# A change to a kernel

A Trainium2 kernel in raw Bass. Each change is traced through the code before it is run; then its result is given, and at the end why.

## The inputs

From the reference program:

~~~python
D_MODEL = 1024
BATCH = 1
SEQ = 512
DEPTH = 2
N_MIXERS = 2
N_MLA_LAYERS = (DEPTH + N_MIXERS - 1) // N_MIXERS
N_RNN_LAYERS = DEPTH // N_MIXERS
N_HEADS = 16
Q_LORA = 384
KV_LORA = 256
QK_NOPE = 64
QK_ROPE = 32
QK_HEAD = QK_NOPE + QK_ROPE
V_HEAD = 64
ROPE_THETA = 10000.0
Q_BLOCK = 128
D_RNN = D_MODEL
RNN_BLOCKS = 4
RNN_BW = D_RNN // RNN_BLOCKS
CONV_W = 4
LRU_C = 8.0
N_EXPERTS = 32
N_GROUPS = 8
EXPERTS_PER_GROUP = N_EXPERTS // N_GROUPS
TOP_K = 2
D_EXPERT = 512
MOE_BLOCK = 128
EPS = 1e-6
kernel_name = "hybrid_mla_rglru_grouped_moe_adaln"
~~~

The reference program's inputs, by name, type and shape:

~~~text
x: float32 [1, 512, 1024]
c: float32 [1, 1024]
positions: int32 [1, 512]
norm_mix: float32 [2, 1024]
norm_ffn: float32 [2, 1024]
w_ada: float32 [2, 1024, 6144]
b_ada: float32 [2, 6144]
mla_w_in: float32 [1, 1024, 672]
mla_q_a_norm: float32 [1, 384]
mla_kv_a_norm: float32 [1, 256]
mla_w_q_b: float32 [1, 384, 1536]
mla_w_kv_b: float32 [1, 256, 2048]
mla_q_norm: float32 [1, 96]
mla_k_norm: float32 [1, 96]
mla_w_o: float32 [1, 1024, 1024]
rnn_w_in: float32 [1, 1024, 2048]
rnn_conv_w: float32 [1, 4, 1024]
rnn_conv_b: float32 [1, 1024]
rnn_lam_f: float32 [1, 1024]
rnn_w_rf: float32 [1, 4, 256, 256]
rnn_b_rf: float32 [1, 1024]
rnn_w_if: float32 [1, 4, 256, 256]
rnn_b_if: float32 [1, 1024]
rnn_lam_b: float32 [1, 1024]
rnn_w_rb: float32 [1, 4, 256, 256]
rnn_b_rb: float32 [1, 1024]
rnn_w_ib: float32 [1, 4, 256, 256]
rnn_b_ib: float32 [1, 1024]
rnn_w_o: float32 [1, 1024, 1024]
w_router: float32 [1024, 32]
router_bias: float32 [32]
moe_w_gu: float32 [2, 32, 1024, 1024]
moe_w_dn: float32 [2, 32, 512, 1024]
~~~

## The kernel

This version passes the check below. Parts that the changes do not touch are left out, as marked.

~~~python
from contextlib import ExitStack
import numpy as np
import concourse.bass as bass
from concourse import mybir
P = 128
F32 = mybir.dt.float32
I32 = mybir.dt.int32
ALU = mybir.AluOpType
ACT = mybir.ActivationFunctionType
AX = mybir.AxisListType
D = 1024
SEQ = 512
KT = D // P
TT = SEQ // P
HALF = 512
H = 16
QL, KVL, ROPE, NOPE, VH = 384, 256, 32, 64, 64
QK = NOPE + ROPE
LAT = QL + KVL + ROPE
RH = ROPE // 2
NE, NG, EPG = 32, 8, 4
FE = 512
FT = FE // P
# ... lines 24 to 56 left out
VROW = {}
# ... lines 58 to 65 left out
STAGES = {}
OWNER = []
def _stage(name, owners):
    STAGES[name] = len(OWNER)
    OWNER.extend(owners)
_stage("setup", "DDD")
_stage("cols0", "DD")
_stage("norm0", "AD" * 4)
_stage("lat", "AD" * 4)
_stage("latT", "ADADA")
_stage("q", "A" * 12)
# ... lines 77 to 83 stand in the diff
_stage("logits0", "A")
_stage("ada1b", "A")
_stage("rank0", "DD")
_stage("ada1g", "AAAA")
_stage("slots0", "DD")
_stage("norm2", "AD" * 4)
_stage("xb0", "DD")
for _b in range(NBLK):
    _stage(f"gate_r{_b}", "AA")
    if _b < NBLK - 1:
        _stage(f"xb{_b + 1}", "DD")
    _stage(f"rg{_b}", "A" * 8)
_stage("proj1", "D" * 8)
_stage("norm3", "AD" * 4)
_stage("logits1", "A")
_stage("rank1", "DD")
_stage("slots1", "DD")
# ... lines 101 to 103 left out
def trunk(nc, x, c, positions, norm_mix, norm_ffn, w_ada, b_ada, mla_w_in, mla_q_a_norm, mla_kv_a_norm,
# ... lines 105 to 108 left out
    with ctx:
        def sb(name, shape, dt=F32):
            return ctx.enter_context(nc.sbuf_tensor(name, shape, dt))
        def sem(name):
            return ctx.enter_context(nc.semaphore(name))
        ps = ctx.enter_context(nc.psum_tensor("ps", [P, 8, HALF], F32))
        ring_gu0 = sb("ring_gu0", [P, KT * D])
        ring_dn0 = sb("ring_dn0", [P, FT * D])
        ring_dn1 = sb("ring_dn1", [P, FT * D])
        ring_gu1 = sb("ring_gu1", [P, KT * D])
        ring_gu = (ring_gu0, ring_gu1)
        ring_dn = (ring_dn0, ring_dn1)
        arena = sb("arena", [P, 18944])
        x_tok = sb("x_tok", [P, TT, D])
        gate_bc = sb("gate_bc", [P, 2, D])
        ident = sb("ident", [P, P])
        ones = sb("ones", [P, P])
        before = sb("before", [P, P])
        pick = sb("pick", [2, 2, P])
        gate_bias = ring_dn0[0:2, 3072:3072 + D]
# ... lines 129 to 142 left out
        ropeg = sb("ropeg", [P, 2, ROPE])
# ... lines 144 to 168 left out
        xn_dram = nc.dram_tensor("xn_dram", [SEQ, D], F32)
        ys_dram = nc.dram_tensor("ys_dram", [4 * SEQ, HALF], F32)
        xn_dram, ys_dram = xn_dram.ap(), ys_dram.ap()
        def view(t, off, *dims):
            n = 1
            for d in dims:
                n *= d
            v = t[:, off:off + n]
            if len(dims) == 2:
                v = v.rearrange("p (a b) -> p a b", a=dims[0])
            elif len(dims) == 3:
                v = v.rearrange("p (a b c) -> p a b c", a=dims[0], b=dims[1])
            assert len(dims) < 4
            return v
        hT = view(arena, 0, KT, SEQ)
        w_in = view(arena, 4096, KT, LAT)
        w_qb = view(arena, 9728, 3, H * QK)
        q_tok = view(arena, 0, TT, H, QK)
        kv_tok = view(arena, 6144, TT, H, NOPE + VH)
        latT = view(arena, 14336, 5, SEQ)
# ... lines 189 to 203 stand in the diff
        mla_small = sb("mla_small", [P, 576])
        trig = arena[:, 17408:17408 + 5 * TT * RH].rearrange("p (n i j) -> p n i j", n=5, i=TT)
        inv_freq = view(mla_small, 0, RH)
        pos_f = view(mla_small, 16, TT)
        table = view(mla_small, 20, 8, TT * RH)
# ... lines 209 to 216 stand in the diff
        mla_big = sb("mla_big", [P, 2 * TT * H + 2 * TT * ROPE])
        rq = view(mla_big, 0, TT, H)
        rk = view(mla_big, TT * H, TT, H)
        k_pe = view(mla_big, 2 * TT * H, TT, ROPE)
        k_pe_raw = view(mla_big, 2 * TT * H + TT * ROPE, TT, ROPE)
# ... lines 222 to 228 stand in the diff
        w_gt = view(arena, 6144, KT, 2 * P)
        w_rg = view(arena, 8192, 8, 2 * P)
        xn_rnn = view(arena, 10240, TT, D)
        pad = SEQ + 3
        xb_pad = view(arena, 10240, 2, pad)
        xc_ = [view(ring_gu0, n * 2 * SEQ, 2, SEQ) for n in range(2)]
        gate_ = [view(ring_gu0, (2 + n) * 2 * SEQ, 2, SEQ) for n in range(2)]
        gtmp = view(arena, 13320, 2, SEQ)
        r_s = view(arena, 14344, 4, SEQ)
        i_s = view(arena, 16392, 4, SEQ)
        t_s = view(ring_dn0, 0, 4, SEQ)
        rc_s = view(ring_dn0, 2048, 4, SEQ)
        yT = view(ring_dn1, 0, KT, SEQ)
# ... lines 242 to 268 left out
        y_pair = [view(t, 0, 2, 2 * D) for t in ring_dn]
        lam_c = sb("lam_c", [P, 2, KT])
        first_s = sb("first_s", [P, 4])
        S = {}
        for name in (
                "x_in", "c_in", "rows_in", "misc_in", "brow_in", "pool_const", "mrow_set", "mrow_in", "c_ready", "ada_in0", "ada_in1",
                "ada_used", "unit", "a_free", "d_free", "dve_order", "act_order", "pool_order", "pool_step", "cols_set",
# ... lines 276 to 282 stand in the diff
                "xT_a", "xT_d", "sil_ready", "hmid_ready", "hmidT_ready", "yo_ready", "stage_in0", "stage_in1",
                "stage_in2", "stage_used", "acc1_zero", "acc1_bias", "y_in0", "y_in1", "y_in2", "y_in3", "ov_done", "out_done",
                "wx_in", "wg_in", "wr_in", "xc_ready", "gz_ready", "gs_ready", "gelu_ready", "t_ready", "rc_ready", "st_ready",
                "y_ready", "lam_abs", "lam_exp"):
            S[name] = ctx.enter_context(nc.semaphore(name))
        OV = [{n: ctx.enter_context(nc.semaphore(f"more{l}_{n}")) for n in (
            "w_in", "idx", "gathered", "xT_made", "xT_ready", "gu_done", "sil", "hmid", "hT_made", "hmidT",
            "dn_done", "yo", "scattered")} for l in range(2)]
        block = ctx.enter_context(nc.Block())
        def bank(g):
            return ps[:, g % 8, :]
        def counts(value):
            return not (isinstance(value, int) and value <= 0)
        def emptied(g):
            who, n = evacuated(g)
            return S["a_free" if who == "A" else "d_free"], n
        def last_of(name, count):
            return {OWNER[g]: g for g in range(STAGES[name], STAGES[name] + count)}.values()
        def mine(name, count, who):
            return [(n, STAGES[name] + n) for n in range(count) if OWNER[STAGES[name] + n] == who]
# ... lines 303 to 309 left out
        def at(i):
            return slice(i, i + 1) if isinstance(i, int) else bass.ds(i, 1)
# ... lines 312 to 317 left out
        NSTEP = H * TT
        ADA_STEP = {0: 0, 4: 1, 5: 2}
        GU = [view(ring_gu1, 0, KT, D), view(ring_gu0, 0, KT, D), view(arena, 0, KT, D)]
        DN = [view(ring_dn0, 0, FT, D), view(ring_dn1, 0, FT, D), view(arena, 8192, FT, D)]
# ... lines 322 to 330 left out
        def _(sp):
            def load_ada(n):
                ch, hf = divmod(n, 2)
                if counts(n - 1):
# ... lines 335 to 362 left out
            for l in range(2):
# ... lines 364 to 423 left out
                with sp.Fori(0, MAX_EXTRA) as u:
# ... lines 425 to 437 left out
        def _(pool):
# ... lines 439 to 441 left out
            then(g.memset(ident[:, :], 0.0))
            then(g.memset(ones[:, :], 1.0))
            then(g.memset(pick[:, :, :], 0.0))
            then(g.affine_select(out=ident[:, :], in_=ident[:, :], compare_op=ALU.not_equal, fill=1.0, base=0,
# ... lines 446 to 464 left out
            then(g.memset(phalf[ROWS:P, :], 1.0))
            for n in range(RH):
                then(g.memset(inv_freq[:, n:n + 1], float(np.float32(10000.0 ** (-n / RH)))))
            g.memset(eps[:, :], EPS).then_inc(S["pool_const"], 1)
            pool.wait_ge(S["ada_used"], 12)
            g.memset(acc1_first, 0.0).then_inc(S["acc1_zero"], 1)
# ... lines 471 to 494 stand in the diff
            g.dma_start(acc1_last[0:1, :], b_ada[1:2, 5 * D:6 * D]).then_inc(S["acc1_bias"], 16)
            for l in range(2):
                if l == 1:
                    for b in range(NBLK):
                        gate_s = gate_[b % 2]
                        pool.wait_ge(S["a_free"], evacuated(STAGES[f"gate_r{b}"] + 1)[1])
# ... lines 501 to 505 left out
                        pool.sem_inc(S["gelu_ready"], 1)
# ... lines 507 to 511 left out
                def gather(t):
# ... lines 513 to 515 left out
                    g.indirect_dma_start(xg[:, t % 2, :], None, xn_dram,
                                         bass.IndirectOffsetOnAxis(ap=tok_idx[:, u:u + 1], axis=0),
                                         bounds_check=SEQ - 1, oob_is_err=False).then_inc(S[f"gathered{t % 2}"], 16)
                def scatter(n):
# ... lines 520 to 522 left out
                    g.indirect_dma_start(ys_dram, bass.IndirectOffsetOnAxis(ap=out_idx[:, col:col + 1], axis=0),
                                         yo[:, n % 2, :], None, bounds_check=4 * SEQ - 1,
# ... lines 525 to 537 left out
                with pool.Fori(0, MAX_EXTRA) as u:
                    with pool.If(n_more > u):
# ... lines 540 to 542 left out
                        pool.sem_inc(S["pool_step"], 1)
                        g.indirect_dma_start(xg[0:ROWS, 0, :], None, xn_dram,
                                             bass.IndirectOffsetOnAxis(ap=idx_in[0:ROWS, :], axis=0),
                                             bounds_check=SEQ - 1, oob_is_err=False).then_inc(o["gathered"], 16)
                        pool.wait_ge(o["yo"], u + 1)
                        pool.sem_inc(S["pool_step"], 1)
                        g.indirect_dma_start(ys_dram, bass.IndirectOffsetOnAxis(ap=idx_out[:, :], axis=0),
                                             yo[:, 0, :], None, bounds_check=4 * SEQ - 1,
# ... lines 551 to 553 left out
                        pool.sem_inc(S["pool_step"], 1)
# ... lines 555 to 558 left out
        def _(pe):
            mm, tr = nc.tensor.matmul, nc.tensor.transpose
# ... lines 561 to 565 left out
            tr(bank(g)[:, 0:NVROW], vrows[:, :], ident[0:NVROW, 0:NVROW]).then_inc(S["unit"], 1)
            tr(bank(g + 1)[:, 0:48], brows[:, :], ident[0:48, 0:48]).then_inc(S["unit"], 1)
            tr(bank(g + 2)[:, 0:7], mrows[:, :], ident[0:7, 0:7]).then_inc(S["unit"], 1)
# ... lines 569 to 583 left out
            def norm_transposes(u):
                xn = NORM_XN[u]
                for k in range(KT):
                    g = STAGES[f"norm{u}"] + k
                    if g >= 8:
                        pe.wait_ge(*emptied(g - 8))
# ... lines 590 to 594 left out
            def project_out(l, src):
                for i in range(TT):
                    for hf in range(2):
                        g = STAGES[f"proj{l}"] + 2 * i + hf
                        if g >= 8:
                            pe.wait_ge(*emptied(g - 8))
                        for k in range(KT):
                            last = mm(bank(g), src[:, k, i * P:(i + 1) * P], w_o[:, k, hf * HALF:(hf + 1) * HALF],
# ... lines 603 to 606 left out
            for last_unit in last_of("norm0", 8):
                pe.wait_ge(*emptied(last_unit))
            for i in range(TT):
                for hf, width in enumerate((HALF, LAT - HALF)):
                    g = STAGES["lat"] + 2 * i + hf
                    if g >= 8:
                        pe.wait_ge(*emptied(g - 8))
                    for k in range(KT):
                        last = mm(bank(g)[:, 0:width], hT[:, k, i * P:(i + 1) * P],
# ... lines 616 to 618 left out
            for ch in range(5):
                g = STAGES["latT"] + ch
                if g >= 8:
                    pe.wait_ge(*emptied(g - 8))
                for i in range(TT):
                    last = tr(bank(g)[:, i * P:(i + 1) * P], lat[:, i, ch * P:(ch + 1) * P], ident[:, :])
                last.then_inc(S["unit"], 1)
            pe.wait_ge(S["w_qb_in"], 16)
            for last_unit in last_of("latT", 5):
                pe.wait_ge(*emptied(last_unit))
            for i in range(TT):
                for n in range(3):
                    g = STAGES["q"] + 3 * i + n
                    if g >= 8:
                        pe.wait_ge(*emptied(g - 8))
                    for k in range(3):
                        last = mm(bank(g), latT[:, k, i * P:(i + 1) * P], w_qb[:, k, n * HALF:(n + 1) * HALF],
                                  start=(k == 0), stop=(k == 2))
                    last.then_inc(S["unit"], 1)
            for n in range(2):
                g = STAGES["ffncols0"] + n
                if g >= 8:
                    pe.wait_ge(*emptied(g - 8))
# ... lines 642 to 644 left out
            for i in range(TT):
                for n in range(4):
                    g = STAGES["kv"] + 4 * i + n
                    if g >= 8:
                        pe.wait_ge(*emptied(g - 8))
                    for k in range(2):
                        last = mm(bank(g), latT[:, 3 + k, i * P:(i + 1) * P], w_kvb[:, k, n * HALF:(n + 1) * HALF],
                                  start=(k == 0), stop=(k == 1))
                    last.then_inc(S["unit"], 1)
            for n in range(4):
                g = STAGES["gate0"] + n
                if g >= 8:
                    pe.wait_ge(*emptied(g - 8))
                pe.wait_ge(S["ada_used"], 2 * (n // 2 + 5))
                sum_rows(g, gate_bc[:, n // 2, :], n // 2, n % 2).then_inc(S["unit"], 1)
            for last_unit in last_of("kv", 16):
# ... lines 661 to 667 stand in the diff
                if counts(h):
# ... lines 669 to 676 stand in the diff
                hb, qt = p // 4, p % 4
                if not tail:
                    if qt == 0:
                        pe.wait_ge(S["qT_ready"], h + 1)
                        pe.wait_ge(S["kT_ready"], h + 1)
                    if counts(s - 3):
                        pe.wait_ge(S["p_ready"], s - 3)
# ... lines 684 to 737 stand in the diff
                pe.wait_ge(*emptied(g - 8))
                for n, ch in enumerate(chunks):
                    last = sum_columns(g, acc1[ch], n * KT)
                last.then_inc(S["unit"], 1)
            pe.wait_ge(S["stage_used"], 3 * KT)
            columns1("ada1a", (0, 1))
            for l in range(2):
                if l == 1:
                    norm_transposes(2)
                    for last_unit in last_of("norm2", 8):
                        pe.wait_ge(*emptied(last_unit))
                    def channels(name, b, w, w_sem):
                        pe.wait_ge(S[w_sem], 16 * (b + 1))
                        for m in range(2):
                            g = STAGES[f"{name}{b}"] + m
                            if g >= 8:
                                pe.wait_ge(*emptied(g - 8))
                            for k in range(KT):
                                last = mm(bank(g), w[:, k, m * P:(m + 1) * P], hT[:, k, :],
# ... lines 757 to 759 left out
                    for b in range(NBLK):
# ... lines 761 to 765 left out
                        for n in range(8):
                            mat, m = divmod(n, 2)
                            g = STAGES[f"rg{b}"] + n
                            if g >= 8:
                                pe.wait_ge(*emptied(g - 8))
                            for k in range(2):
                                last = mm(bank(g), w_rg[:, 2 * mat + k, m * P:(m + 1) * P], xc_[b % 2][:, k, :],
# ... lines 773 to 777 left out
                    for ks in (range(ready), range(ready, KT)):
                        if ks[0]:
                            pe.wait_ge(S["y_ready"], NBLK)
                        for n in range(2 * TT):
                            i, hf = divmod(n, 2)
                            g = STAGES["proj1"] + n
                            if ks[0] == 0:
                                pe.wait_ge(*emptied(g - 8))
                            for k in ks:
                                last = mm(bank(g), yT[:, k, i * P:(i + 1) * P], w_o[:, k, hf * HALF:(hf + 1) * HALF],
# ... lines 788 to 791 left out
                for last_unit in last_of(f"norm{2 * l + 1}", 8):
                    pe.wait_ge(*emptied(last_unit))
                pe.wait_ge(S["router_in"], 16)
                g = STAGES[f"logits{l}"]
                if g >= 8:
                    pe.wait_ge(*emptied(g - 8))
                for i in range(TT):
                    for k in range(KT):
                        last = mm(bank(g)[:, i * NE:(i + 1) * NE], hT[:, k, i * P:(i + 1) * P], router_w[:, k, :],
# ... lines 801 to 807 left out
                for n in range(2):
                    pe.wait_ge(*emptied(g + n - 8))
# ... lines 810 to 817 left out
                if l == 0:
                    for n in range(4):
                        pe.wait_ge(*emptied(STAGES["ada1g"] + n - 8))
                        sum_rows(STAGES["ada1g"] + n, acc1[(2, 5)[n // 2]], None, n % 2).then_inc(S["unit"], 1)
                g = STAGES[f"slots{l}"] - 2
                for n in range(2, 4):
                    pe.wait_ge(*emptied(g + n - 8))
# ... lines 825 to 834 left out
                for last_unit in last_of(f"norm{2 * l + 1}", 8):
                    pe.wait_ge(*emptied(last_unit))
                for last_unit in last_of(f"logits{l}", 1):
                    pe.wait_ge(*emptied(last_unit))
                for last_unit in last_of(f"rank{l}", 2):
                    pe.wait_ge(*emptied(last_unit))
                for last_unit in last_of(f"slots{l}", 2):
                    pe.wait_ge(*emptied(last_unit))
                if l == 0:
                    for last_unit in last_of("ada1b", 1):
                        pe.wait_ge(*emptied(last_unit))
                    for last_unit in last_of("ada1g", 4):
                        pe.wait_ge(*emptied(last_unit))
# ... lines 848 to 887 left out
                pe.sem_inc(OV[l]["dn_done"], 1)
# ... lines 889 to 930 left out
        def _(act):
# ... lines 932 to 940 left out
            for n, src in enumerate((mla_q_norm, mla_k_norm)):
                act.dma_start(ropeg[:, n, :], src[0, NOPE:QK].partition_broadcast(P)).then_inc(S["misc_in"], 16)
# ... lines 943 to 951 left out
            act.dma_start(mrows[5:6, 0:NOPE], mla_q_norm[0:1, 0:NOPE]).then_inc(S["mrow_in"], 16)
            act.dma_start(mrows[6:7, 0:NOPE], mla_k_norm[0:1, 0:NOPE]).then_inc(S["mrow_in"], 16)
            act.dma_start(router_w[:, :, :], w_router.rearrange("(k p) n -> p k n", p=P)).then_inc(S["router_in"], 16)
            act.wait_ge(S["pool_const"], 1)
            def rms_stats(u):
                xn = NORM_XN[u]
                for i in range(TT):
# ... lines 959 to 962 left out
                    last = A(xn[:, i, :], x_tok[:, i, :], ACT.Square, accum_out=ss[:, i:i + 1])
                then(last)
                A(std[:, :], ss[:, :], ACT.Sqrt, bias=eps[:, :], scale=1.0 / D).then_inc(S["ss_ready"], 1)
            def modulated(u):
                act.wait_ge(S["mod_ready"], u + 1)
                for k, g in mine(f"norm{u}", KT, "A"):
                    act.wait_ge(S["unit"], g + 1)
                    A(hT[:, k, :], bank(g), ACT.Identity, scale=scale_col[:, u, k:k + 1],
                      bias=shift_col[:, u, k:k + 1]).then_inc(S["a_free"], 1)
            rms_stats(0)
            modulated(0)
            for n, g in mine("lat", 8, "A"):
                act.wait_ge(S["unit"], g + 1)
                i = n // 2
                A(lat[:, i, 0:HALF], bank(g), ACT.Copy).then_inc(S["a_free"], 1)
                act.wait_ge(*emptied(g))
                act.wait_ge(*emptied(g + 1))
                then(A(lat_sq_tmp, lat[:, i, 0:QL], ACT.Square, accum_out=lat_ss[:, 0, i:i + 1]))
                then(A(lat_sq_tmp[:, 0:KVL], lat[:, i, QL:QL + KVL], ACT.Square,
                       accum_out=lat_ss[:, 1, i:i + 1]))
            A(lat_r[:, 0, :], lat_ss[:, 0, :], ACT.Sqrt, bias=eps[:, :], scale=1.0 / QL)
            A(lat_r[:, 1, :], lat_ss[:, 1, :], ACT.Sqrt, bias=eps[:, :], scale=1.0 / KVL).then_inc(S["lat_stat"], 1)
# ... lines 985 to 987 left out
            A(lam_t[:, 1, :], lam_t[:, 0, :], ACT.Exp, scale=-1.0).then_inc(S["lam_exp"], 1)
            for ch, g in mine("latT", 5, "A"):
                act.wait_ge(S["unit"], g + 1)
                A(latT[:, ch, :], bank(g), ACT.Copy, scale=mcols[:, ch:ch + 1]).then_inc(S["a_free"], 1)
            def head_squares(n, out, in_):
                if counts(n - 1):
# ... lines 994 to 996 left out
            for n, g in mine("q", 12, "A"):
                act.wait_ge(S["unit"], g + 1)
                A(q_flat[:, n * HALF:(n + 1) * HALF], bank(g), ACT.Copy).then_inc(S["a_free"], 1)
                if n % 3 == 2:
                    i = n // 3
                    act.wait_ge(S["a_free"], evacuated(g)[1])
                    head_squares(i, sq_tmp[:, i % 2, :], q_flat[:, i * H * QK:(i + 1) * H * QK])
            act.wait_ge(S["unit"], STAGES["q"] + 12)
            for n, g in mine("kv", 16, "A"):
                act.wait_ge(S["unit"], g + 1)
                A(kv_flat[:, n * HALF:(n + 1) * HALF], bank(g), ACT.Copy).then_inc(S["a_free"], 1)
                if n % 4 == 3:
                    i = n // 4
                    act.wait_ge(S["a_free"], evacuated(g)[1])
                    head_squares(TT + i, sq_tmp[:, i % 2, 0:H * NOPE].rearrange("p (h d) -> p h d", h=H),
                                 kv_tok[:, i, :, 0:NOPE])
            act.wait_ge(S["qk_var"], 1)
            A(rq, rq, ACT.Sqrt, bias=eps[:, :], scale=1.0 / QK)
            A(rk, rk, ACT.Sqrt, bias=eps[:, :], scale=1.0 / QK).then_inc(S["qk_std"], 1)
            def q_out(h, hb):
                act.wait_ge(S["qkT_made"], h + 1)
                A(qT[0:QK, hb, :], ps[0:QK, 0, :], ACT.Copy, scale=q_gain[0:QK, :]).then_inc(S["qT_ready"], 1)
            def head_step(it, p, last_pair=False, tail=False):
# ... lines 1020 to 1038 stand in the diff
            with act.Fori(1, H // 2 - 1) as it:
                for p in range(8):
# ... lines 1041 to 1050 stand in the diff
                A(shift_col[:, u, :], bank(g)[:, 0:KT], ACT.Copy)
                A(scale_col[:, u, :], bank(g)[:, KT:2 * KT], ACT.Copy).then_inc(S["a_free"], 1)
            for l in range(2):
                if l == 1:
                    rms_stats(2)
                    modulated(2)
                    for b in range(NBLK):
                        if counts(b - 1):
                            act.wait_ge(S["y_ready"], b - 1)
                        for m, g in mine(f"gate_r{b}", 2, "A"):
                            act.wait_ge(S["unit"], g + 1)
                            A(gate_[b % 2][:, m, :], bank(g), ACT.Copy).then_inc(S["a_free"], 1)
                        act.wait_ge(S["gz_ready"], b + 1)
                        A(gtmp, gtmp, ACT.Sigmoid, scale=GELU_SCALE).then_inc(S["gs_ready"], 1)
                        if counts(b):
                            act.wait_ge(S["y_ready"], b)
                        for n in range(8):
# ... lines 1068 to 1072 left out
                            last = A(dst, bank(g), ACT.Sigmoid, bias=vcols[:, col:col + 1])
                            last.then_inc(S["a_free"], 1)
                        act.wait_ge(S["a_free"], evacuated(STAGES[f"rg{b}"] + 7)[1])
# ... lines 1076 to 1087 left out
                (_, g), = mine(f"logits{l}", 1, "A")
                act.wait_ge(S["unit"], g + 1)
                A(scores.rearrange("p i e -> p (i e)"), bank(g)[:, 0:TT * NE], ACT.Sigmoid).then_inc(S["a_free"], 1)
                if l == 0:
                    columns1("ada1b", 3)
                    for n, g in mine("ada1g", 4, "A"):
# ... lines 1094 to 1096 left out
                        if n < 2:
                            A(gate_bc[:, 0, hf * HALF:(hf + 1) * HALF], bank(g), ACT.Copy).then_inc(S["a_free"], 1)
                        else:
                            A(gate_bc[rows, 1, HALF:D], bank(g)[rows, :], ACT.Copy).then_inc(S["a_free"], 1)
                base = NB * l
                u = 2 * l + 1
                def rows_out(t):
# ... lines 1104 to 1106 left out
                    for k in range(4):
                        last = A(xgT[:, t % 2, k, :], ps[:, 0, k * P:(k + 1) * P], ACT.Identity,
                                 scale=scale_col[:, u, k:k + 1], bias=shift_col[:, u, k:k + 1])
# ... lines 1110 to 1118 left out
                for n in range(NB):
# ... lines 1120 to 1126 left out
                    A(hsil[:, n % 2, :], ps[:, 2 + n % 2, 0:FQ], ACT.Silu).then_inc(S["sil_ready"], 1)
# ... lines 1128 to 1132 left out
                with act.Fori(0, MAX_EXTRA) as ub:
                    with act.If(n_more > ub):
# ... lines 1135 to 1140 left out
                        A(hsil[:, 0, :], ps[:, 2, 0:FQ], ACT.Silu).then_inc(o["sil"], 1)
# ... lines 1142 to 1145 left out
        def _(dve):
# ... lines 1147 to 1164 left out
            def shift_out(u, g, col0, bias):
                dve.wait_ge(S["unit"], g + 1)
                src = bank(g)[:, col0:col0 + KT]
# ... lines 1168 to 1170 left out
            def scale_out(u, g, col0, bias):
                dve.wait_ge(S["unit"], g + 1)
                src = bank(g)[:, col0:col0 + KT]
                name = "norm_mix" if u % 2 == 0 else "norm_ffn"
                gain = vcols[:, VROW[name] + (u // 2) * KT:VROW[name] + (u // 2 + 1) * KT]
                if bias is not None:
                    then(v.tensor_tensor(scale_col[:, u, :], src, bias, ALU.add))
                    src = scale_col[:, u, :]
                return v.scalar_tensor_tensor(out=scale_col[:, u, :], in0=src, scalar=1.0, in1=gain,
                                              op0=ALU.add, op1=ALU.mult)
            def modulation0(u, stage, ch):
                g = STAGES[stage]
                b = [bcols[:, c2 * KT:(c2 + 1) * KT] for c2 in CHUNKS[ch:ch + 2]]
                shift_out(u, g, 0, b[0]).then_inc(S["d_free"], 1)
                scale_out(u, g + 1, 0, b[1]).then_inc(S["d_free"], 1)
                dve.wait_ge(S["d_free"], evacuated(g + 1)[1])
                dve.sem_inc(S["mod_ready"], 1)
# ... lines 1188 to 1190 left out
            for n, (dst, width) in enumerate(((vcols, NVROW), (bcols, 48), (mcols, 7))):
                g = STAGES["setup"] + n
                dve.wait_ge(S["unit"], g + 1)
                v.tensor_copy(dst[:, :], bank(g)[:, 0:width]).then_inc(S["d_free"], 1)
            dve.wait_ge(S["d_free"], 3)
# ... lines 1196 to 1201 left out
            v.tensor_copy(q_gain[0:QK, :], mcols[0:QK, 5:6]).then_inc(S["lam_abs"], 1)
# ... lines 1203 to 1215 left out
            def modulated(u):
                for k, g in mine(f"norm{u}", KT, "D"):
                    dve.wait_ge(S["unit"], g + 1)
                    v.tensor_scalar(hT[:, k, :], bank(g), scale_col[:, u, k:k + 1], shift_col[:, u, k:k + 1],
                                    ALU.mult, ALU.add).then_inc(S["d_free"], 1)
            normalise(0)
            modulated(0)
            for n, g in mine("lat", 8, "D"):
                dve.wait_ge(S["unit"], g + 1)
                v.tensor_copy(lat[:, n // 2, HALF:LAT], bank(g)[:, 0:LAT - HALF]).then_inc(S["d_free"], 1)
# ... lines 1226 to 1254 left out
            for ch, g in mine("latT", 5, "D"):
                dve.wait_ge(S["unit"], g + 1)
                v.tensor_scalar(latT[:, ch, :], bank(g), mcols[:, ch:ch + 1], None, ALU.mult
                                ).then_inc(S["d_free"], 1)
# ... lines 1259 to 1268 left out
            for n, tabs in enumerate(((rope_c1q, rope_s2q, rope_s1q, rope_c2q), (rope_c1k, rope_s2k, rope_s1k, rope_c2k))):
                for tab, fn, part in zip(tabs, (cos, sin, sin, cos), (0, 1, 0, 1)):
                    gain = ropeg[:, n:n + 1, part * RH:(part + 1) * RH].to_broadcast([P, TT, RH])
                    then(v.tensor_tensor(tab, fn, gain, ALU.mult))
            for i in range(TT):
                ada_half(4 + i)
                dve.wait_ge(S["sq_ready"], i + 1)
                v.tensor_reduce(rq[:, i, :], sq_tmp[:, i % 2, :].rearrange("p (h d) -> p h d", h=H), AX.X, ALU.add
                                ).then_inc(S["sq_used"], 1)
            modulation0(1, "ffncols0", 2)
            qx1, qx2 = q_tok[:, :, :, NOPE:NOPE + RH], q_tok[:, :, :, NOPE + RH:QK]
            wide = [t.rearrange("p i (o j) -> p i o j", o=1).to_broadcast([P, TT, H, RH])
                    for t in (rope_c1q, rope_s2q, rope_s1q, rope_c2q)]
            qt_ = [rope_tmp[:, n, :].rearrange("p (i h j) -> p i h j", i=TT, h=H) for n in range(4)]
            rope_pairs(qx1, qx2, qx1, qx2, wide, None, qt_)
            dve.sem_inc(S["ropeq_done"], 1)
# ... lines 1285 to 1287 left out
            then(v.tensor_tensor(k_pe, k_pe_raw, k_pe_raw, ALU.mult))
            then(v.tensor_reduce(pe_ss, k_pe, AX.X, ALU.add))
            rope_pairs(k_pe[:, :, 0:RH], k_pe[:, :, RH:ROPE], k_pe_raw[:, :, 0:RH], k_pe_raw[:, :, RH:ROPE],
                       (rope_c1k, rope_s2k, rope_s1k, rope_c2k), None, kt_)
            for i in range(TT):
                dve.wait_ge(S["sq_ready"], TT + i + 1)
                v.tensor_reduce(rk[:, i, :], sq_tmp[:, i % 2, 0:H * NOPE].rearrange("p (h d) -> p h d", h=H),
                                AX.X, ALU.add).then_inc(S["sq_used"], 1)
                dve.wait_ge(S["sq_used"], TT + i + 1)
                ins = v.tensor_scalar(rk[:, i, :], rk[:, i, :], pe_ss[:, i:i + 1], None, ALU.add)
# ... lines 1298 to 1303 left out
            v.reciprocal(rq, rq)
            v.reciprocal(rk, rk).then_inc(S["rope_done"], 1)
            for n, g in mine("gate0", 4, "D"):
                dve.wait_ge(S["unit"], g + 1)
                if n < 2:
                    v.tensor_copy(gate_bc[:, 0, n * HALF:(n + 1) * HALF], bank(g)).then_inc(S["d_free"], 1)
                else:
                    rows = slice((n - 2) * ROWS, (n - 1) * ROWS)
                    v.tensor_copy(gate_bc[rows, 1, 0:HALF], bank(g)[rows, :]).then_inc(S["d_free"], 1)
            def k_out(h, hb):
                dve.wait_ge(S["qkT_made"], h + 1)
                v.tensor_scalar(kT[0:QK, hb, :], ps[0:QK, 1, :], mcols[0:QK, 6:7], None, ALU.mult
                                ).then_inc(S["kT_ready"], 1)
            def ada_row(r, j, ch):
                dve.wait_ge(S[f"stage_in{j}"], r * 16 + 16)
                if counts(r):
                    dve.wait_ge(S["stage_used"], r * 3 + j - 2)
                k = r % KT if isinstance(r, int) else r
                v.scalar_tensor_tensor(out=acc1[ch], in0=stage[:, j, :], scalar=c_act[:, at(k)], in1=acc1[ch],
                                       op0=ALU.mult, op1=ALU.add).then_inc(S["stage_used"], 1)
            def head_step(it, p, last_pair=False, tail=False):
                s = it * 8 + p
                if not tail:
# ... lines 1327 to 1350 stand in the diff
            dve.wait_ge(S["acc1_bias"], 16)
            for p in range(8):
                head_step(0, p)
            with dve.Fori(1, H // 2 - 1) as it:
                for p in range(8):
                    head_step(it, p)
            for p in range(8):
# ... lines 1358 to 1366 stand in the diff
            then(v.reciprocal(z, z))
            then(v.tensor_tensor(z, z, e_, ALU.mult))
            then(v.tensor_tensor(z2, z, z, ALU.mult))
            then(v.tensor_scalar(ser, z2, 1.0 / 17, 1.0 / 15, ALU.mult, ALU.add))
            for odd in (13, 11, 9, 7, 5, 3, 1):
                then(v.tensor_tensor(ser, ser, z2, ALU.mult))
# ... lines 1373 to 1376 left out
            def residual(l):
                if l == 0:
                    dve.wait_ge(S["acc1_bias"], 48)
                for i in range(TT):
                    for hf in range(2):
# ... lines 1382 to 1387 left out
                        v.tensor_tensor(prod[:, hf, :], bank(g), gate_bc[:, 0, part], ALU.mult
                                        ).then_inc(S["d_free"], 1)
                        dve.wait_ge(S["d_free"], evacuated(g)[1])
                        ins = v.tensor_tensor(x_tok[:, i, part], x_tok[:, i, part], prod[:, hf, :], ALU.add)
                    ins.then_inc(S["resid_ready"], 1)
            for l in range(2):
                if l == 1:
# ... lines 1395 to 1399 left out
                    def convolution(b):
                        xc = xc_[b % 2]
                        if counts(b - 1):
                            dve.wait_ge(S["unit"], STAGES[f"rg{b - 2}"] + 8)
                        if counts(b):
                            dve.wait_ge(S["xc_ready"], b)
                        for m, g in mine(f"xb{b}", 2, "D"):
                            dve.wait_ge(S["unit"], g + 1)
                            v.tensor_copy(xb_pad[:, m, 2:2 + SEQ], bank(g)).then_inc(S["d_free"], 1)
                        dve.wait_ge(S["d_free"], evacuated(STAGES[f"xb{b}"] + 1)[1])
                        for tap in range(4):
                            for m in range(2):
                                ch = 2 * b + m
                                w = vcols[:, VROW["conv_w"] + tap * KT + ch:VROW["conv_w"] + tap * KT + ch + 1]
                                src = xb_pad[:, m, tap:tap + SEQ]
                                if tap == 0:
                                    bias = vcols[:, VROW["conv_b"] + ch:VROW["conv_b"] + ch + 1]
                                    ins = v.tensor_scalar(xc[:, m, :], src, w, bias, ALU.mult, ALU.add)
                                else:
                                    ins = v.scalar_tensor_tensor(out=xc[:, m, :], in0=src, scalar=w, in1=xc[:, m, :],
# ... lines 1420 to 1456 left out
                dve.wait_ge(S["a_free"], evacuated(STAGES[f"logits{l}"])[1])
# ... lines 1458 to 1504 left out
                v.tensor_copy(cnt, bank(g)[:, 0:NE]).then_inc(S["d_free"], 1)
                dve.wait_ge(S["d_free"], evacuated(g)[1])
# ... lines 1507 to 1532 left out
                v.scalar_tensor_tensor(out=flat(row_at), in0=flat(blk), scalar=-float(ROWS),
                                       in1=bank(g + 1)[:, 0:TT * NE], op0=ALU.mult, op1=ALU.add
                                       ).then_inc(S["d_free"], 1)
                dve.wait_ge(S["d_free"], evacuated(g + 1)[1])
# ... lines 1537 to 1557 left out
                v.scalar_tensor_tensor(out=slot, in0=bank(gs_)[:, 0:NCOL], scalar=-1.0, in1=empty, op0=ALU.add,
                                       op1=ALU.add).then_inc(S["d_free"], 1)
                dve.wait_ge(S["d_free"], evacuated(gs_)[1])
# ... lines 1561 to 1573 left out
                v.tensor_copy(wtab[:, :], bank(gs_ + 1)[:, 0:NCOL]).then_inc(S["d_free"], 1)
                dve.wait_ge(S["d_free"], evacuated(gs_ + 1)[1])
# ... lines 1576 to 1602 left out
                if l == 0:
                    dve.wait_ge(S["a_free"], evacuated(STAGES["ada1g"] + 3)[1])
# ... lines 1605 to 1664 left out
~~~

## The check

Each version is built for the chip and then run in the instruction-level simulator with its race detector on. The run must end, and the outputs must be finite and agree with the reference within bounds. A version can fail by a data race, a semaphore race, a deadlock, NaN or inf, wrong values, a read of memory that it has not written, or a refusal by the build. The simulator fills memory that was never written with NaN and refuses most reads of bytes that still belong to an earlier tile. The race detector takes semaphore waits and drains, with what follows from them, as order. Queue order serves between TensorE's matmuls and transposes, except in the row-tile case below; on another engine it does not order a compute instruction's write after an earlier compute instruction's read, whatever the distance. It also counts as data races, when nothing orders them, two engines on one PSUM bank and 32-partition quadrant, reads included; two matmuls from different row tiles of one tiling mode into one bank and quadrant; and two Pool instructions in which different Q7 cores both read or both write the same 16 partitions, the cores being counted from each operand's start partition. A wait on an engine's compute instruction covers its earlier compute instructions. Most reads of SBUF or PSUM bytes last written under another tensor's name are refused, padding included.

## Change 1, to the kernel above

~~~diff
--- before.py
+++ after.py
@@ -77,7 +77,6 @@
 _stage("ffncols0", "DD")
 _stage("kv", "A" * 16)
 _stage("gate0", "DDDD")
-_stage("oT", "AD" * 4)
 _stage("proj0", "D" * 8)
 _stage("ada1a", "A")
 _stage("norm1", "AD" * 4)
@@ -189,15 +188,13 @@
         xn_mla = view(arena, 14336, TT, D)
         lat = view(ring_dn1, 0, TT, LAT)
         w_kvb = view(ring_dn1, 0, 2, H * (NOPE + VH))
-        o_tok = view(ring_dn1, 0, TT, D)
         w_o = view(ring_gu1, 0, KT, D)
-        oT = view(arena, 0, KT, SEQ)
-        probs = view(arena, 16896, 2, SEQ)
-        probsT = view(arena, 17920, 2, TT, P)
-        qn = view(ring_dn0, 0, 2, TT, QK)
-        kn = view(ring_dn0, 768, 2, TT, QK)
-        qT = view(ring_dn0, 1536, 2, SEQ)
-        kT = view(ring_dn0, 2560, 2, SEQ)
+        oT = view(ring_dn1, 0, H // 2, SEQ)
+        probsT = view(arena, 14336, 2, TT, SEQ)
+        qn = view(ring_dn0, 0, TT, QK)
+        kn = view(ring_dn0, 384, TT, QK)
+        qT = view(ring_dn0, 768, 2, SEQ)
+        kT = view(ring_dn0, 1792, 2, SEQ)
         rope_tmp = view(ring_gu1, 0, 4, TT * H * RH)
         sq_tmp = view(ring_dn0, 0, 2, H * QK)
         lat_sq_tmp = view(arena, 16896, QL)
@@ -209,8 +206,9 @@
         rope_c1q, rope_s2q, rope_s1q, rope_c2q, rope_c1k, rope_s2k, rope_s1k, rope_c2k = [
             table[:, n, :].rearrange("p (a b) -> p a b", a=TT) for n in range(8)]
         nmax = view(mla_small, 532, 4)
-        rsum = view(mla_small, 536, 2, TT)
-        rrec = view(mla_small, 544, TT)
+        rsum = sb("rsum", [P, 2 * TT])
+        rrec = sb("rrec", [P, 2 * TT])
+        probs = [view(ring_dn0, 2816, SEQ), view(ring_dn0, 3328, SEQ), view(arena, 18432, SEQ), view(mla_small, 20, SEQ)]
         lat_ss = view(mla_small, 548, 2, TT)
         lat_r = view(mla_small, 556, 2, TT)
         pe_ss = view(mla_small, 564, TT)
@@ -222,7 +220,6 @@
         q_gain = view(mla_small, 568, 1)
         q_flat = view(arena, 0, TT * H * QK)
         kv_flat = view(arena, 6144, TT * H * (NOPE + VH))
-        o_heads = view(ring_dn1, 0, TT, H, VH)
         rope_k_tmp = view(arena, 17728, 4, TT * RH)
         prod = view(arena, 16896, 2, HALF)
         w_xb = view(arena, 4096, KT, 2 * P)
@@ -276,7 +273,7 @@
                 "mod_ready", "resid_ready", "ss_ready", "rstd_ready", "xn_ready", "w_in_in", "w_qb_in", "w_kvb_in",
                 "w_o_in", "angle_ready", "trig_ready", "ropeq_done", "lat_stat", "lat_scaled", "sq_ready", "sq_used", "qk_var",
                 "qk_std", "rope_done", "qkn_ready", "qkT_made", "qT_ready", "kT_ready", "s_ready", "nmax_ready",
-                "p_ready", "pT_made", "pT_a", "pT_d", "pv_done", "rrec_ready", "o_done", "router_in",
+                "p_ready", "pn_ready", "pT_made", "pT_a", "pT_d", "pv_done", "rrec_ready", "o_done", "router_in",
                 "scores_ready", "chosen_ready", "order_ready", "hot_ready", "hot_wt_ready", "xn_saved",
                 "slots_ready", "more_ready", "xg_clear", "gathered0", "gathered1", "scattered0",
                 "scattered1", "gu_in0", "gu_in1", "gu_in2", "dn_in0", "dn_in1", "dn_in2", "gu_done", "dn_done", "xT_made", "hT_made",
@@ -471,24 +468,31 @@
             pool.wait_ge(S["acc1_zero"], 1)
             g.dma_start(acc1_first[0:1, :], b_ada[1:2, 0:3 * D]).then_inc(S["acc1_bias"], 16)
             pool.wait_ge(S["rope_done"], 1)
-            def head_inputs(it, hb):
-                h = it * 2 + hb
-                if counts(it * 2 + hb - 1):
-                    pool.wait_ge(S["qkT_made"], it * 2 + hb - 1)
-                g.tensor_tensor(qn[:, hb, :, :], q_tok[:, :, at(h), :].rearrange("p i o d -> p i (o d)"),
+            def head_inputs(h):
+                if counts(h):
+                    pool.wait_ge(S["qkT_made"], h)
+                g.tensor_tensor(qn, q_tok[:, :, at(h), :].rearrange("p i o d -> p i (o d)"),
                                 rq[:, :, at(h)].to_broadcast([P, TT, QK]), ALU.mult)
-                g.tensor_tensor(kn[:, hb, :, 0:NOPE],
+                g.tensor_tensor(kn[:, :, 0:NOPE],
                                 kv_tok[:, :, at(h), 0:NOPE].rearrange("p i o d -> p i (o d)"),
                                 rk[:, :, at(h)].to_broadcast([P, TT, NOPE]), ALU.mult)
-                g.tensor_tensor(kn[:, hb, :, NOPE:QK], k_pe, rk[:, :, at(h)].to_broadcast([P, TT, ROPE]),
+                g.tensor_tensor(kn[:, :, NOPE:QK], k_pe, rk[:, :, at(h)].to_broadcast([P, TT, ROPE]),
                                 ALU.mult).then_inc(S["qkn_ready"], 1)
-            head_inputs(0, 0)
-            head_inputs(0, 1)
-            with pool.Fori(1, H // 2) as it:
-                head_inputs(it, 0)
-                head_inputs(it, 1)
+            def scaled_pair(it, last_pair=False):
+                for p in range(8):
+                    pool.wait_ge(S["rrec_ready"], it * 8 + p + 1)
+                    g.tensor_tensor(probs[p % 4], probs[p % 4], rrec[:, p:p + 1].to_broadcast([P, SEQ]), ALU.mult
+                                    ).then_inc(S["pn_ready"], 1)
+                    if p % 4 == 3 and not last_pair:
+                        head_inputs(it * 2 + 2 + p // 4)
+            head_inputs(0)
+            head_inputs(1)
+            scaled_pair(0)
+            with pool.Fori(1, H // 2 - 1) as it:
+                scaled_pair(it)
+            scaled_pair(H // 2 - 1, last_pair=True)
             g.memset(acc1_next, 0.0).then_inc(S["acc1_zero"], 1)
-            pool.wait_ge(S["o_done"], H)
+            pool.wait_ge(S["o_done"], H // 2 + 1)
             g.memset(acc1_last, 0.0).then_inc(S["acc1_zero"], 1)
             pool.wait_ge(S["acc1_zero"], 3)
             g.dma_start(acc1_next[0:1, :], b_ada[1:2, 3 * D:5 * D]).then_inc(S["acc1_bias"], 16)
@@ -661,7 +665,7 @@
                 pe.wait_ge(*emptied(last_unit))
             for last_unit in last_of("gate0", 4):
                 pe.wait_ge(*emptied(last_unit))
-            def head_transposes(h, hb):
+            def head_transposes(h):
                 pe.wait_ge(S["qkn_ready"], h + 1)
                 if counts(h):
                     pe.wait_ge(S["qT_ready"], h)
@@ -669,8 +673,18 @@
                     pe.wait_ge(S["kT_ready"], h)
                 for b, src in ((0, qn), (1, kn)):
                     for i in range(TT):
-                        last = tr(ps[0:QK, b, i * P:(i + 1) * P], src[:, hb, i, :], ident[:, :])
+                        last = tr(ps[0:QK, b, i * P:(i + 1) * P], src[:, i, :], ident[:, :])
                 last.then_inc(S["qkT_made"], 1)
+            def pair_output(it):
+                pe.wait_ge(S["pT_a"], it * 4)
+                pe.wait_ge(S["pT_d"], it * 4)
+                pe.wait_ge(S["o_done"], it)
+                for kt in range(TT):
+                    for hb in range(2):
+                        last = mm(ps[hb * VH:(hb + 1) * VH, 7, :],
+                                  kv_tok[:, kt, at(it * 2 - 2 + hb), NOPE:NOPE + VH].rearrange("p o d -> p (o d)"),
+                                  probsT[:, hb, kt, :], start=(kt == 0), stop=(kt == TT - 1))
+                last.then_inc(S["pv_done"], 1)
             def head_step(it, p, last_pair=False, tail=False):
                 s = it * 8 + p
                 h = it * 2 + p // 4
@@ -684,54 +698,31 @@
                     mm(ps[:, 2 + qt, :], qT[0:QK, hb, qt * P:(qt + 1) * P], kT[0:QK, hb, :],
                        start=True, stop=True).then_inc(S["s_ready"], 1)
                     if qt == 2 and not (last_pair and p == 6):
-                        head_transposes(h + 1, (hb + 1) % 2)
-                if not (isinstance(s, int) and (s < 2 or s >= NSTEP + 2)):
-                    pe.wait_ge(S["p_ready"], s - 1)
+                        head_transposes(h + 1)
+                if p == 3 and counts(it):
+                    pair_output(it)
+                if not (isinstance(s, int) and (s < 3 or s >= NSTEP + 3)):
+                    pe.wait_ge(S["pn_ready"], s - 2)
                     if p % 2 == 1:
-                        pe.wait_ge(S["pT_a"], (it * 4 + (p - 3) // 2) + 1)
+                        if counts(it * 4 + (p - 3) // 2):
+                            pe.wait_ge(S["pT_d"], it * 4 + (p - 3) // 2)
                     else:
-                        if counts((it * 4 + (p - 4) // 2) + 1):
-                            pe.wait_ge(S["pT_d"], (it * 4 + (p - 4) // 2) + 1)
+                        pe.wait_ge(S["pT_a"], it * 4 + (p - 2) // 2)
                     for kt in range(TT):
-                        last = tr(ps[:, 6, kt * P:(kt + 1) * P], probs[:, p % 2, kt * P:(kt + 1) * P], ident[:, :])
+                        last = tr(ps[:, 6, kt * P:(kt + 1) * P], probs[(p - 3) % 4][:, kt * P:(kt + 1) * P], ident[:, :])
                     last.then_inc(S["pT_made"], 1)
-                if not (isinstance(s, int) and s < 3):
-                    hv, qv = it * 2 + (p - 3) // 4, (p - 3) % 4
-                    if isinstance(s, int) and s >= NSTEP + 2:
-                        if p % 2 == 1:
-                            pe.wait_ge(S["pT_a"], (it * 4 + (p - 3) // 2) + 1)
-                        else:
-                            if counts((it * 4 + (p - 4) // 2) + 1):
-                                pe.wait_ge(S["pT_d"], (it * 4 + (p - 4) // 2) + 1)
-                    if qv == 0:
-                        if counts(hv):
-                            pe.wait_ge(S["o_done"], hv)
-                    for kt in range(TT):
-                        last = mm(ps[:, 7, qv * VH:(qv + 1) * VH], probsT[:, (p - 3) % 2, kt, :],
-                                  kv_tok[:, kt, at(hv), NOPE:NOPE + VH].rearrange("p o d -> p (o d)"),
-                                  start=(kt == 0), stop=(kt == TT - 1))
-                    last.then_inc(S["pv_done"], 1)
-            head_transposes(0, 0)
+            head_transposes(0)
             for p in range(8):
                 head_step(0, p)
-            with pe.Fori(1, H // 2 - 1) as it:
+            for it in range(1, H // 2 - 1):
                 for p in range(8):
                     head_step(it, p)
             for p in range(8):
                 head_step(H // 2 - 1, p, last_pair=True)
-            for p in range(3):
+            for p in range(4):
                 head_step(H // 2, p, tail=True)
-            pe.wait_ge(S["o_done"], H)
-            for k in range(KT):
-                g = STAGES["oT"] + k
-                if g >= 8:
-                    pe.wait_ge(*emptied(g - 8))
-                for i in range(TT):
-                    last = tr(bank(g)[:, i * P:(i + 1) * P], o_tok[:, i, k * P:(k + 1) * P], ident[:, :])
-                last.then_inc(S["unit"], 1)
+            pe.wait_ge(S["o_done"], H // 2 + 1)
             pe.wait_ge(S["w_o_in"], 16)
-            for last_unit in last_of("oT", 8):
-                pe.wait_ge(*emptied(last_unit))
             project_out(0, oT)
             def columns1(name, chunks):
                 g = STAGES[name]
@@ -1020,19 +1011,24 @@
                 s = it * 8 + p
                 if not tail:
                     act.wait_ge(S["nmax_ready"], s + 1)
-                    if counts(s - 1):
-                        act.wait_ge(S["pT_made"], s - 1)
-                    A(probs[:, p % 2, :], ps[:, 2 + p % 4, :], ACT.Exp, bias=nmax[:, p % 4:p % 4 + 1],
-                      accum_out=rsum[:, p // 4, p % 4:p % 4 + 1]).then_inc(S["p_ready"], 1)
-                if p % 2 == 0 and not (isinstance(s, int) and (s < 2 or s >= NSTEP + 2)):
-                    act.wait_ge(S["pT_made"], s - 1)
                     if counts(s - 3):
-                        act.wait_ge(S["pv_done"], s - 3)
-                    A(probsT[:, 0, :, :], ps[:, 6, :].rearrange("p (a b) -> p a b", a=TT), ACT.Copy
+                        act.wait_ge(S["pT_made"], s - 3)
+                    A(probs[p % 4], ps[:, 2 + p % 4, :], ACT.Exp, bias=nmax[:, p % 4:p % 4 + 1],
+                      accum_out=rsum[:, p:p + 1]).then_inc(S["p_ready"], 1)
+                if p % 2 == 1 and not (isinstance(s, int) and (s < 3 or s >= NSTEP + 3)):
+                    act.wait_ge(S["pT_made"], s - 2)
+                    if p >= 3 and counts(it):
+                        act.wait_ge(S["pv_done"], it)
+                    hb, qt = (p - 3) % 8 // 4, (p - 3) % 4
+                    A(probsT[:, hb, :, qt * P:(qt + 1) * P], ps[:, 6, :].rearrange("p (a b) -> p a b", a=TT), ACT.Copy
                       ).then_inc(S["pT_a"], 1)
+                if p == 4 and counts(it):
+                    act.wait_ge(S["pv_done"], it)
+                    A(oT[:, at(it - 1), :].rearrange("p o q -> p (o q)"), ps[:, 7, :], ACT.Copy).then_inc(S["o_done"], 1)
                 if p % 4 == 2 and not tail and not (last_pair and p == 6):
                     q_out(it * 2 + p // 4 + 1, (p // 4 + 1) % 2)
             act.wait_ge(S["cols_set"], 1)
+            act.sem_inc(S["o_done"], 1)
             q_out(0, 0)
             for p in range(8):
                 head_step(0, p)
@@ -1041,10 +1037,8 @@
                     head_step(it, p)
             for p in range(8):
                 head_step(H // 2 - 1, p, last_pair=True)
-            head_step(H // 2, 0, tail=True)
-            for k, g in mine("oT", 8, "A"):
-                act.wait_ge(S["unit"], g + 1)
-                A(oT[:, k, :], bank(g), ACT.Copy).then_inc(S["a_free"], 1)
+            for p in range(5):
+                head_step(H // 2, p, tail=True)
             def columns1(name, u):
                 g = STAGES[name]
                 act.wait_ge(S["unit"], g + 1)
@@ -1327,24 +1321,19 @@
                     dve.wait_ge(S["s_ready"], s + 1)
                     v.tensor_reduce(nmax[:, p % 4:p % 4 + 1], ps[:, 2 + p % 4, :], AX.X, ALU.max, negate=True
                                     ).then_inc(S["nmax_ready"], 1)
-                if p % 2 == 1 and not (isinstance(s, int) and (s < 2 or s >= NSTEP + 2)):
-                    dve.wait_ge(S["pT_made"], s - 1)
-                    if counts(s - 3):
-                        dve.wait_ge(S["pv_done"], s - 3)
-                    v.tensor_copy(probsT[:, 1, :, :], ps[:, 6, :].rearrange("p (a b) -> p a b", a=TT)
+                if not (isinstance(s, int) and (s < 1 or s >= NSTEP + 1)):
+                    dve.wait_ge(S["p_ready"], s)
+                    r = (p - 1) % 8
+                    v.reciprocal(rrec[:, r:r + 1], rsum[:, r:r + 1]).then_inc(S["rrec_ready"], 1)
+                if p % 2 == 0 and not (isinstance(s, int) and (s < 3 or s >= NSTEP + 3)):
+                    dve.wait_ge(S["pT_made"], s - 2)
+                    if p >= 3 and counts(it):
+                        dve.wait_ge(S["pv_done"], it)
+                    hb, qt = (p - 3) % 8 // 4, (p - 3) % 4
+                    v.tensor_copy(probsT[:, hb, :, qt * P:(qt + 1) * P], ps[:, 6, :].rearrange("p (a b) -> p a b", a=TT)
                                   ).then_inc(S["pT_d"], 1)
                 if p % 4 == 2 and not tail and not (last_pair and p == 6):
                     k_out(it * 2 + p // 4 + 1, (p // 4 + 1) % 2)
-                if p % 4 == 2 and not (isinstance(s, int) and s < 6):
-                    hv = it * 2 + p // 4 - 1
-                    dve.wait_ge(S["p_ready"], s - 2)
-                    v.reciprocal(rrec, rsum[:, (p // 4 + 1) % 2, :]).then_inc(S["rrec_ready"], 1)
-                    dve.wait_ge(S["rrec_ready"], hv + 1)
-                    dve.wait_ge(S["pv_done"], s - 2)
-                    v.tensor_tensor(o_heads[:, :, at(hv), :].rearrange("p i o d -> p i (o d)"),
-                                    ps[:, 7, 0:TT * VH].rearrange("p (i d) -> p i d", i=TT),
-                                    rrec.rearrange("p (i o) -> p i o", o=1).to_broadcast([P, TT, VH]), ALU.mult
-                                    ).then_inc(S["o_done"], 1)
                 if p in ADA_STEP and not tail:
                     ada_row(it, ADA_STEP[p], ADA_STEP[p])
             k_out(0, 0)
@@ -1358,9 +1347,6 @@
                 head_step(H // 2 - 1, p, last_pair=True)
             for p in range(3):
                 head_step(H // 2, p, tail=True)
-            for k, g in mine("oT", 8, "D"):
-                dve.wait_ge(S["unit"], g + 1)
-                v.tensor_copy(oT[:, k, :], bank(g)).then_inc(S["d_free"], 1)
             dve.wait_ge(S["lam_exp"], 1)
             e_, z, z2, ser = lam_t[:, 1, :], lam_t[:, 0, :], lam_t[:, 3, :], lam_c.rearrange("p a b -> p (a b)")
             then(v.tensor_scalar(z, e_, 2.0, None, ALU.add))
~~~

### Trace

1. The hunks, in order.
 - Stage list: `oT` (8 units, owners AD) goes; every later unit number falls by 8.
 - Views: `o_tok` goes; `oT` moves to `ring_dn1` 0..4096; `probsT` becomes arena 14336..18432; `qn`, `kn` lose a buffer; `qT` is at 768, `kT` at 1792.
 - `rsum`, `rrec` become tensors of 8 columns; `probs` is a list of four 512-wide views; `o_heads` goes.
 - Semaphore `pn_ready` is added.
 - Pool: `head_inputs(h)` and `scaled_pair`, which multiplies `probs` by `rrec`; the `o_done` target becomes 9.
 - PE: `pair_output` into bank 7, transposes three steps late, an unrolled loop, a four-step tail, no `oT` transposes.
 - ACT: four `probs`, odd evacuations, the `oT` copy, an early `sem_inc` on `o_done`, a five-step tail.
 - DVE: a reciprocal each step, even evacuations, no head output.

2. Do the new views overlap anything live? In `ring_dn0`, qn is 0..384, kn 384..768, qT 768..1792, kT 1792..2816, `probs[0]` 2816..3328, `probs[1]` 3328..3840. All fit in 4096. `sq_tmp` covers 0..3072 and `gate_bias` 3072..4096. DVE's `sq_tmp` reads precede `rope_done`, which Pool waits for. ACT's first `probs` write follows `nmax_ready`, then `s_ready`, then PE's gate0 waits. Closed.

3. `probs[3]` is `mla_small` 20..532, exactly `table` (8*64). The tables are last read by DVE's `rope_pairs`, before `rope_done`; ACT writes at p=3 after DVE's `nmax_ready`. `nmax` at 532 and `q_gain` at 568 are outside. `probs[2]` ends at 18944, the arena's size. `probsT` covers the dead `latT`, `trig` and `rope_k_tmp`; `kv_tok` ends at 6144+8192=14336, so it only touches it. The lines naming `stage` and the `acc1` views are left out, so their addresses cannot be tested here. Growth is 64 bytes, and the whole SBUF sum cannot be formed.

4. Is each probability buffer ordered? At step s, ACT waits `pT_made` >= s-3, so the transpose of step s-4, its last reader, is complete. It writes `probs[p % 4]` and `rsum[:, p:p+1]`. DVE at step s waits `p_ready` >= s and reciprocates column (p-1)%8 of step s-1. Pool at step s waits `rrec_ready` >= s+1: step 0 needs 1, from DVE step 1; step 63 needs 64, from DVE tail step 64. PE at step s waits `pn_ready` >= s-2, which is step s-3, and transposes `probs[(p - 3) % 4]`. At s=3 that is buffer 0; at s=10, p=2, it is (-1)%4=3, for step 7. Agreed.

5. Reuse of `rsum` and `rrec` is eight steps apart. ACT's `pT_made` wait covers step s-4 through Pool and DVE, so the column of s-8 is free. DVE's `p_ready` >= s covers Pool step s-5, later than s-9. Neither write rests on queue order.

6. Is bank 6 free before each transpose? For odd s, step s-4 is odd and belongs to DVE; evacuations so far must be (s-3)/2. The wait is `it * 4 + (p - 3) // 2`: s=5 gives 1, s=9 gives 4-1=3, both right. For even s, ACT must have done (s-2)/2: s=4 gives 1, s=8 gives 4-1=3. ACT waits `pT_made` >= s-2 at odd p, DVE at even p, so the two readers are separated by PE's next transpose.

7. Is `probsT` overwritten while it is read? Pair it-1 is evacuated up to s=8*it+2, by DVE. `pair_output(it)` at p=3 waits `pT_a` and `pT_d` >= 4*it, all eight blocks. Pair it is written from p=3 on, after `pv_done` >= it. At p=0..2 the writes still finish pair it-1, whose earlier `pv_done` wait the same engine has passed. The index (p-3)%8//4 is 0 for p=3..6 and 1 for p=7,0,1,2. Every block has one writer before the first read.

8. Are the two interleaved groups in bank 7 legal? Outputs are partitions 0..63 and 64..127, each 512 fp32 wide, with K=128 for both: one row tile, two column tiles. The Trainium skill's PSUM page says `first_mm` clears only the bank times the quadrants written. Head 0's start clears quadrants 0 and 1, head 1's start 2 and 3. Neither clears the other's bits.

9. Is the product right? `lhsT` is V[key, d] for head 2*it-2+hb and the moving operand is probsT[key, q], giving O^T[d, q]. ACT copies it to `oT[it-1]`; partition hb*64+d of chunk it-1 is feature (2*it-2+hb)*64+d, which is the K ordering `project_out` needs. Scaling before the transpose is by query row, the partition of `probs`, so `rrec[:, p:p+1]` is the right axis. Pool's operands are all SBUF.

10. Count `o_done`. `act.sem_inc` gives 1; copies at p=4 for it=1..8 give 8; total 9, equal to H//2+1. `pair_output(1)` waits for 1, `pair_output(8)` for 8, after the seventh copy. Could a copy's increment and the sequencer's mix? The first copy waits `pv_done` 1, which PE gives after seeing `o_done` 1. Both come from ACT, ordered.

11. Does Pool block PE in a ring? `head_inputs(2)` follows Pool step 3 and waits `qkT_made` 2, given at PE step 2. PE step 6 waits `qkn_ready` 3. Pool step 3 needs DVE step 4's reciprocal, which needs scores 0..4, issued by PE before step 6, and exp 3, issued by ACT. `head_inputs(3)` follows Pool step 7 and is needed at PE step 10; DVE step 8 needs only score 8 and exp 7. `head_inputs(3)` waits `qkT_made` 3, from PE step 6. No cycle. The loop it=6 yields heads 14 and 15; `last_pair` skips 16.

12. Can `pair_output` stall its own supply? Its needs at p=3 are ACT's evacuation at p=1 and DVE's at p=2, supplied by PE transposes at p=1 and p=2. DVE's p=2 work waits for nothing later than PE step p=2. ACT's p=3 evacuation waits for PE's p=3 transpose, after `pair_output`; nothing in `pair_output` needs it.

13. Tail, it=8. PE steps 64..66 transpose 61..63; step 67 runs `pair_output(8)` with both counts 32. ACT evacuates 62 at step 65 and copies at p=4; DVE takes 61 and 63 at steps 64 and 66. Totals are 32 and 32. Closed.

14. Single-buffered `qn`: `head_inputs(h)` waits `qkT_made` >= h, so head h-1's transposes are done. PE's `qT_ready` and `kT_ready` waits guard banks 0 and 1 as heads follow each other.

15. After attention, proj0 begins at unit 60, bank 4; dropping eight units leaves all banks modulo 8 unchanged. PE has waited `o_done` 9, covering ACT's reads, and `pT_d` 32, covering DVE's. `prod` overlaps `probsT`, but is written after proj0's `unit`, itself after the last read of `probsT`. `acc1_last` is cleared after `o_done` 9. `w_kvb`, which shared `ring_dn1`, was last read before kv was emptied. SP's later loads into `ring_dn1` are in lines left out; nothing printed contradicts them.

16. The riskiest access is `probsT`, one buffer shared by two writers and a whole-pair reader; `act.wait_ge(S["pv_done"], it)` with DVE's twin closes it. No fault was found in the printed lines; what remains is the unprinted `acc1` and `stage` placement and the later `ring_dn1` loads. The forecast is a pass.

Verdict before the run: it passes the check (chance of passing: 78 in 100).

### Result

The version passed the check. It also gave the right result on a Trainium2 chip.

## Why change 1 passed

A near version was refused by the build:

~~~text
AssertionError: a register-held lhsT / LDWEIGHTS address is not supported with float32 operands
  line 562, in trunk: @block.tensor
  line 719, in _: head_step(it, p)
  line 703, in head_step: pair_output(it)
  line 684, in pair_output: last = mm(ps[hb * VH:(hb + 1) * VH, 7, :],
~~~

From that version to this one:

~~~diff
--- before.py
+++ after.py
@@ -482,5 +482,5 @@
                 for p in range(8):
                     pool.wait_ge(S["rrec_ready"], it * 8 + p + 1)
-                    g.tensor_scalar(probs[p % 4], probs[p % 4], rrec[:, p:p + 1], None, ALU.mult
+                    g.tensor_tensor(probs[p % 4], probs[p % 4], rrec[:, p:p + 1].to_broadcast([P, SEQ]), ALU.mult
                                     ).then_inc(S["pn_ready"], 1)
                     if p % 4 == 3 and not last_pair:
@@ -715,5 +715,5 @@
             for p in range(8):
                 head_step(0, p)
-            with pe.Fori(1, H // 2 - 1) as it:
+            for it in range(1, H // 2 - 1):
                 for p in range(8):
                     head_step(it, p)
~~~

`pair_output` makes `kv_tok[:, kt, at(it * 2 - 2 + hb), NOPE:NOPE + VH]` the stationary operand of an fp32 matmul. In the kernel before the change the same `kv_tok` slice was the moving operand, and `probsT` with static indices was the stationary one, so `with pe.Fori(1, H // 2 - 1) as it:` put a register-held address only on the moving side.

The operand swap makes that loop fatal. The near version kept the `pe.Fori` line, so `it` was a register and `at` returned `bass.ds(i, 1)`. The message refuses it: "a register-held lhsT / LDWEIGHTS address is not supported with float32 operands", with frames from `head_step(it, p)` through `pair_output(it)` to that matmul.

This version writes `for it in range(1, H // 2 - 1):`. Then `it` is an int, `at` returns a plain slice, and each stationary address is fixed at build time. The rule comes from the message. ACT, DVE and Pool keep their register loops, with no stationary operand among their instructions.

After the build, the semaphore counts hold: `pair_output(8)` finds 32 evacuations on `pT_a`, 32 on `pT_d` and `o_done` at 8.

The trace in hindsight. The recount agrees: 32 odd and 32 even evacuations, `o_done` 9, unit 60 on bank 4. Steps 4 to 7 and 10 to 15 carry much of the ordering of the pass.

The gap is the build rule. Step 1 notes "an unrolled loop" and step 9 names V as `lhsT`, but no step asks whether that address is an int or a register, so the real risk was passed by unexamined.

Steps 3, 15 and 16 left the `acc1` and `stage` placement and the later `ring_dn1` loads to lines left out; the passing run settles those doubts for this version.

To carry over. When a change swaps matmul operands, check whether the new stationary operand is float32 and indexed by a register loop variable; the builder refuses that, and a Python `range` loop makes the address static.
